# A change to a kernel

A Trainium2 kernel in raw Bass. Each change is traced through the code before it is run; then its result is given, and at the end why.

## The inputs

From the reference program:

~~~python
D_MODEL = 1024
BATCH = 1
SEQ = 256
DEPTH = 1
MOBA_HEAD_DIM = 64
MOBA_HEADS = (D_MODEL // 2) // MOBA_HEAD_DIM
MOBA_WIDTH = MOBA_HEADS * MOBA_HEAD_DIM
MOBA_BLOCK = 256
MOBA_TOPK = 3
Q_BLOCK = 128
GLA_HEADS = 4
GLA_VAL_DIM = (D_MODEL // 2) // GLA_HEADS
GLA_KEY_DIM = GLA_VAL_DIM // 2
GLA_VWIDTH = GLA_HEADS * GLA_VAL_DIM
GLA_KWIDTH = GLA_HEADS * GLA_KEY_DIM
GLA_GATE_RANK = 16
GLA_GATE_TAU = 16.0
GLA_CHUNK = 64
MIX_WIDTH = MOBA_WIDTH + GLA_VWIDTH
IN_COLS = 3 * MOBA_WIDTH + 2 * GLA_KWIDTH + 2 * GLA_VWIDTH + GLA_GATE_RANK
D_FF = 256 * ((8 * D_MODEL // 3 + 255) // 256)
CONV_WIDTH = 3
ROPE_THETA = 10000.0
EPS = 1e-6
MIX_WIDTH_2 = 256
CONV_K = 3
GMLP_GROUPS = 4
GMLP_CHUNK = 128
HEAD_DIM = 64
SB_HEADS = MIX_WIDTH_2 // HEAD_DIM
FOX_HEADS = MIX_WIDTH_2 // HEAD_DIM
N_BRANCH = 4
FFN_HIDDEN = -(-8 * D_MODEL // (3 * 256)) * 256
N_IN = sum(IN_SPLIT_SIZES)
_drawn_inputs = setup_inputs
def setup_inputs(seed=0):
    out = dict(first_inputs(seed))
    for name, value in second_inputs(seed + 1).items():
        if name != "x":
            out[name + "_2"] = value
    return out
def setup_inputs(seed=0):
    import zlib
    import numpy as np
    out = dict(_drawn_inputs(seed))
    spreads = {}
    factors = {'gla_norm_g': 4.744,
     'ffn_norm_g': 3.013,
     'conv_b': 3.082,
     'gmlp_ln_g_2': 5.066,
     'gmlp_ln_b_2': 22.05,
     'fox_q_norm_g_2': 7.994,
     'fox_k_norm_g_2': 8.0,
     'b_spatial_2': 2.783,
     'norm_ffn_g_2': 2.798}
    for name, (base, spread) in spreads.items():
        noise = np.random.default_rng([zlib.crc32(name.encode()), seed]).standard_normal(out[name].shape)
        drawn = base * np.exp(spread * noise) if base else spread * noise
        out[name] = __import__('jax').numpy.asarray(drawn.astype(out[name].dtype))
    for name, factor in factors.items():
        out[name] = (out[name] * factor).astype(out[name].dtype)
    return out
~~~

## The kernel

This version passes the check below. Parts that the changes do not touch are left out, as marked.

~~~python
from contextlib import ExitStack
import numpy as np
import concourse.bass as bass
from concourse import mybir
ALU = mybir.AluOpType
ACT = mybir.ActivationFunctionType
F32 = mybir.dt.float32
F32R = mybir.dt.float32r
AX_X = mybir.AxisListType.X
P = 128
T = 256
TT = T // P
D = 1024
# ... lines 14 to 16 left out
HD = 64
# ... lines 18 to 20 left out
GLA_H, GLA_K, GLA_V = 4, 64, 128
# ... lines 22 to 24 left out
FOX_H = 4
# ... lines 26 to 33 left out
VALUE_PAIRS = [("mv0", "mv1"), ("gv0", "gv1")]
# ... lines 35 to 76 left out
def build(nc, x_in, slabs_in, vec_in, cst_in, out):
    with ExitStack() as ctx:
# ... lines 79 to 87 left out
        yhi = sb("yhi", [P, KT, T], F32R)
        ylo = sb("ylo", [P, KT, T], F32R)
# ... lines 90 to 99 left out
        ps = ctx.enter_context(nc.psum_tensor("ps", [P, 8, 512], F32))
# ... lines 101 to 112 left out
        def C(at, n=128):
# ... lines 114 to 130 left out
        S = {}
        def s(name):
            if name not in S:
                S[name] = sem(name)
            return S[name]
        raw_full = [sem(f"raw_full{i}") for i in range(RAW)]
        hi_made = sem("hi_made")
        lo_made = sem("lo_made")
# ... lines 139 to 161 left out
        def tenant(name, bank, gives_back=1):
            filled, freed = sum(n > 0 for n in tenants[bank]), sum(tenants[bank])
            tenants[bank].append(gives_back)
            lease[name] = (bank, filled + 1, freed, gives_back)
        def bank(name):
            return ps[:, lease[name][0], :]
        def full(name):
            return bank_full[lease[name][0]], lease[name][1]
        def fills(name):
            return bank_full[lease[name][0]], 1
        def frees(name):
            return bank_free[lease[name][0]], 1
        def given_back(name):
            b, _, before, gives_back = lease[name]
            return bank_free[b], before + gives_back
        def part_given(name, n):
            b, _, before, _ = lease[name]
            return bank_free[b], before + n
        def take_bank(pe, name):
            b, _, n, _ = lease[name]
            if n:
                pe.wait_ge(bank_free[b], n)
# ... lines 184 to 190 left out
        for L in GLA_LEVELS:
            for par in range(2):
                tenant(f"lev{L}_{par}", (2, 5)[par] if L == 0 else 3 + par)
        tenant("go0", 4)
        tenant("go1", 3)
        for j in range(2):
            tenant(f"gs{j}", 4 - j)
# ... lines 198 to 205 stand in the diff
            tenant(f"n1_{q}", (2, 5, 6, 7, 3, 4)[q], 2 if q < 4 else 4)
        for tt in range(TT):
            tenant(f"rows1_0_{tt}", tt)
# ... lines 209 to 218 left out
        for q in range(6):
            tenant(f"n2_{q}", (4, 5, 6, 7, 2, 3)[q], 2 if q < 4 else 4)
        for n, b in (("v", 0), ("sv", 1), ("sq", 2), ("sk", 3), ("fq", 6), ("fk", 7), ("fv", 0), ("cc", 1), ("cx", 0),
                     ("cb", 1), ("u", 0)):
            tenant(n, b, 2 if n in ("fq", "fk") else 1)
        tenant("f", 4)
# ... lines 225 to 239 stand in the diff
        tenant("gm", 6)
        for m in range(4):
            for j in range(2):
                for c in range(2):
                    tenant(f"l{2 + j}_{m}_{c}", 4 + 2 * j + c)
            for n in range(N_BRANCH):
                tenant(f"br{m}_{n}", 4 + n)
# ... lines 247 to 299 left out
        def piece(at, *shape):
            n = int(np.prod(shape))
            assert at + n <= arena_w, (at, shape)
            v = arena[:, at:at + n]
            if len(shape) == 1:
                return v
            names = "abcd"[:len(shape)]
            return v.rearrange(f"p ({' '.join(names)}) -> p {' '.join(names)}", **dict(zip(names, shape)))
# ... lines 308 to 327 left out
        mv = piece(13568, TT, 2, 256)
        osq = [piece(512 * j, 2, T) for j in range(2)]
# ... lines 330 to 336 stand in the diff
        hid = [[piece(8192 + 1024 * j + 512 * k, 2, T) for j in range(2)] for k in range(2)]
        up = [[piece(4096 + 1024 * j + 512 * k, 2, T) for j in range(2)] for k in range(2)]
# ... lines 339 to 345 stand in the diff
        sv = piece(8192, TT, 256)
        fqp, fkp = piece(5632, FOX_H, T), piece(9216, FOX_H, T)
        fv = piece(10240, TT, 256)
        fz = piece(10752, T)
        uT, vt = piece(11264, 2, T), piece(11776, TT, 256)
        vn = piece(12288, TT, 256)
# ... lines 352 to 358 stand in the diff
        mh_all, ml_all = (t[:, :, :].rearrange("p k c -> p (k c)")[:, 0:1024].rearrange("p (a b) -> p a b", a=4)
                          for t in (smh, sml))
        def exact(at):
            return fixed[:, at - C_HEAD:at - C_HEAD + P]
        def pair_of(t, chunk):
            return t[:, chunk:chunk + 2, :].rearrange("p a b -> p (a b)")
        def small_half(t, j):
            return t[:, :, :].rearrange("p k c -> p (k c)")[:, 512 * j:512 * j + 512]
        stick_parts = [[pair_of(t, chunk)[:, 0:384] for t in (yhi, ylo)] for chunk in (2, 6)]
# ... lines 368 to 370 left out
        def small_parts(dst):
            small = V("small").rearrange("p (k c) -> p k c", k=KT)
            return [(dst[:, :, 0:GATE_RANK], small[:, :, 0:GATE_RANK]),
# ... lines 374 to 380 stand in the diff
            L = GLA_LEVELS[1 + i]
# ... lines 382 to 387 left out
        def _(sp):
# ... lines 389 to 396 left out
            for n in range(RAW, 4 * RAW):
                sp.wait_ge(lo_made, n - RAW + 1)
                pairs = [p for p in VALUE_PAIRS if IN1[n] in p]
# ... lines 400 to 417 left out
            with sp.Fori(4, NS // RAW) as i:
                for j in range(RAW):
                    sp.wait_ge(lo_made, i * RAW + (j + 1 - RAW))
                    sp.dma_start(raw[:, j, :], slabs_in[i * RAW + j]).then_inc(raw_full[j], 16)
            for n in range(NS // RAW * RAW, NS):
                sp.wait_ge(lo_made, n - RAW + 1)
# ... lines 424 to 428 left out
            for last in range(2):
                cols = slice(D // 2 + last * D // 4, D // 2 + (last + 1) * D // 4)
                sp.wait_ge(s("h_made"), 16 + last)
                sp.dma_start(out[P:T, cols], h[:, 1, cols]).then_inc(s("out_sent"), 16)
# ... lines 433 to 504 left out
        def _(act):
# ... lines 506 to 520 left out
            def first_root(tt, total, bias):
                me.step(act, act.activation(stat(0, 6 + 2 * tt), total, ACT.Ln, bias=bias))
                act.activation(norm_scale(0, tt), stat(0, 6 + 2 * tt), ACT.Exp, scale=-0.5).then_inc(s("rstd_made"), 1)
            def first_turned():
                for kt in range(0, KT, 2):
                    act.wait_ge(*full(f"n0_{kt // 2}"))
# ... lines 527 to 536 left out
            def tile_turned(n, tt):
                for kt in range(KT):
                    name, k = turned_at(n, tt, kt)
                    if k == 0:
                        act.wait_ge(*full(name))
                    act.activation(xhi[:, kt, tt * P:(tt + 1) * P], bank(name)[:, k * P:(k + 1) * P], ACT.Copy,
                                   scale=V(f"ng{n}")[:, kt:kt + 1]).then_inc(s("xhi_made"), 1)
            def rows_out(n, i, tt):
                name = f"rows{n}_{i}_{tt}"
                act.wait_ge(*full(name))
                act.activation(rows_of[n][i][:, tt, :], bank(name)[:, 0:256], ACT.Copy).then_inc(*frees(name))
            def evacuate(name, dst, func=ACT.Copy, scale=1.0):
                act.wait_ge(*full(name))
# ... lines 550 to 552 left out
                return act.activation(dst, src, func, scale=scale).then_inc(*frees(name))
# ... lines 554 to 559 left out
            act.activation(row_half(hiw[:, 0, :], 0), row_half(raw[:, 0, :], 0), ACT.Copy).then_inc(s("half_hi"), 1)
            act.wait_ge(raw_full[0], 16)
            act.activation(row_half(hiw[:, 0, :], 1), row_half(raw[:, 0, :], 1), ACT.Copy).then_inc(hi_made, 1)
# ... lines 563 to 566 left out
            act.wait_ge(*full("z"))
            for c in range(2):
                act.activation(zb[:, c, :], bank("z")[:, c * T:(c + 1) * T], ACT.Identity,
                               bias=V("bgate")[:, c:c + 1]).then_inc(*frees("z"))
# ... lines 571 to 575 left out
            def decay(i):
                act.wait_ge(*((s("level_diff"), i) if i else (s("first_diff"), 1)))
                act.activation(Dl[i % 2], Dl[i % 2], ACT.Exp, scale=1.0 / GATE_TAU).then_inc(s("decay"), 1)
            def diag01():
                for par in range(2):
                    act.wait_ge(*full(f"lev128_{par}"))
                    act.activation(Aoff[:, par], bank(f"lev128_{par}")[:, 0:256].rearrange(
                        "p (a b) -> p a b", a=2), ACT.Copy).then_inc(*frees(f"lev128_{par}"))
            def softmax_head(hh, pre, pex):
                act.wait_ge(s("max_made"), hh + 1)
                c = 48 + 8 * (hh % 2)
                if hh >= 2:
                    act.wait_ge(*full(turned_name(hh - 2)))
                act.activation(pex[hh % 2][:, 0:128], bank(f"{pre}{hh % 8}")[:, 0:128], ACT.Exp, scale=SCALE,
                               bias=st[:, c:c + 1], accum_out=st[:, c + 2:c + 3]).then_inc(s("exp_made"), 1)
                act.activation(pex[hh % 2][:, 128:384], bank(f"{pre}{hh % 8}")[:, 128:384], ACT.Exp, scale=SCALE,
                               bias=st[:, c + 1:c + 2], accum_out=st[:, c + 3:c + 4])\
                   .then_inc(*frees(f"{pre}{hh % 8}"))
            def turned_name(hh):
                return f"mt{hh}" if hh < 8 else f"ft{hh - 8}"
# ... lines 596 to 607 stand in the diff
                               scale=1.0 / GLA_V, bias=eps).then_inc(*frees(f"gs{j}"))
            def gla_root(j):
                act.wait_ge(*given_back(f"gs{j}"))
                act.activation(orr[j], orr[j], ACT.Exp, scale=-0.5).then_inc(s("o_rstd"), 1)
            def gla_hi(j):
                act.wait_ge(s("gy_made"), j + 1)
                act.activation(yhi[:, 4 + 2 * j:6 + 2 * j, :], orr[j], ACT.Copy).then_inc(s("gy_hi"), 1)
# ... lines 615 to 620 left out
            for k in range(2, 12):
# ... lines 622 to 632 left out
                if k == 10:
                    for j in range(2):
                        act.wait_ge(*full(f"go{j}"))
# ... lines 636 to 648 left out
                        gla_root(j)
                if k >= 6:
# ... lines 651 to 658 stand in the diff
            tables("natural_log_exp_and_others")
            gla_hi(1)
            rnd(14)
# ... lines 662 to 671 stand in the diff
            square(1, 0, 0)
            for tt in range(TT):
# ... lines 674 to 679 left out
            def ffn_step(k, f, i=None):
                splits = ffn_splits(k, f)
                par = f % 2
                for j in range(2):
                    for n in splits[j]:
                        rnd(n, i)
                    if i is None and f == 0 and j == 0:
                        act.wait_ge(*hidden_full(k, 0, 0))
                        act.activation((hid if k == "ffn1" else up)[0][0], ps[:, 4, :].rearrange("p (a b) -> p a b", a=2),
                                       ACT.Copy).then_inc(hidden_free(k, 0, 0)[0], 1)
# ... lines 690 to 726 left out
            def y_high(k, f, i=None):
# ... lines 728 to 734 left out
                act.activation(yhi[:, 2 * par:2 * par + 2, :].rearrange("p a b -> p (a b)"), gt[par],
                               ACT.Copy).then_inc(s(f"g_hi_{k}"), 1)
# ... lines 737 to 776 left out
            def y_hi(k, chunk, src, wait):
                act.wait_ge(*wait)
                act.activation(yhi[:, chunk:chunk + 2, :], src, ACT.Copy).then_inc(s(f"y_hi{k}"), 1)
            def stick_a(i):
# ... lines 781 to 783 left out
                me.step(act, act.activation(ea[i % 2], zs[i % 2], ACT.Abs))
                me.step(act, act.activation(ea[i % 2], ea[i % 2], ACT.Exp, scale=-1.0))
# ... lines 786 to 794 stand in the diff
                act.activation(fsq[j], src.rearrange("p (a b) -> p a b", a=2), ACT.Square)
                act.activation(small_half(smh, j), src, ACT.Square).then_inc(s("f_sq"), 1)
            def fox_norms():
                for j, n in enumerate(("fqs", "fks")):
                    act.wait_ge(*full(n))
                    act.activation(frs[j], bank(n).rearrange("p (a b) -> p a b", a=2), ACT.Ln,
                                   scale=1.0 / HD, bias=eps).then_inc(*frees(n))
                    act.wait_ge(*given_back(n))
                    act.activation(frs[j], frs[j], ACT.Exp, scale=-0.5).then_inc(s("f_rstd"), 1)
# ... lines 804 to 809 left out
            for k in range(19):
# ... lines 811 to 813 left out
                if k == 4:
                    act.wait_ge(*full("f"))
                    act.activation(fz, bank("f")[:, 0:T], ACT.Identity, bias=V("bf")).then_inc(*frees("f"))
# ... lines 817 to 822 left out
                rnd(b2 + k + 3)
                if k == 8:
# ... lines 825 to 832 stand in the diff
                        act.activation(yv[:, c, :], xc[:, c, :], ACT.Copy,
                                       scale=V("wc2")[:, 4 + c:5 + c]).then_inc(s("yv_tap"), 1)
                if k == 15:
                    y_hi("a", 0, yv, (s("ya_made"), 1))
                if 11 <= k <= 14:
# ... lines 838 to 845 stand in the diff
                    act.activation(uT, uT, ACT.Gelu_apprx_tanh)
                    for tt in range(TT):
# ... lines 848 to 858 left out
            for m in range(4):
# ... lines 860 to 872 left out
                act.activation(merged(smh, m), macc[m % 2], ACT.Copy).then_inc(s("merged_hi"), 1)
# ... lines 874 to 885 left out
        def _(dve):
            me = Chain("dve_step")
            def res(n, i=None):
                dve.wait_ge(hi_made, n + 1 if i is None else n + 1 + 6 * i)
                dve.tensor_tensor(low[:, n % SPLIT, :], raw[:, n % RAW, :], hiw[:, n % SPLIT, :].bitcast(F32),
                                  ALU.subtract).then_inc(lo_made, 1)
            def first_level_diff():
# ... lines 893 to 896 left out
                dve.tensor_tensor(early, mid, g_early, ALU.subtract).then_inc(s("first_diff"), 1)
# ... lines 898 to 909 left out
            def first_turned():
                for kt in range(KT):
                    if kt % 2:
                        dve.wait_ge(s("odd_made"), kt // 2 + 1)
                    dve.scalar_tensor_tensor(
                        out=xlo[:, kt, :], in0=bank(f"n0_{kt // 2}")[:, kt % 2 * T:(kt % 2 + 1) * T],
                        scalar=V("ng0")[:, kt:kt + 1], in1=xhi[:, kt, :].bitcast(F32), op0=ALU.mult,
                        op1=ALU.subtract).then_inc(*frees(f"n0_{kt // 2}"))
# ... lines 918 to 1010 left out
            for half, (high, low_half) in enumerate((((s("half_hi"), 1), (s("half_lo"), 1)), ((hi_made, 1), (lo_made, 1)))):
# ... lines 1012 to 1018 left out
                dve.tensor_tensor(row_half(low[:, 0, :], half), row_half(raw[:, 0, :], half),
                                  row_half(hiw[:, 0, :], half).bitcast(F32), ALU.subtract).then_inc(*low_half)
            dve.wait_ge(*full("tok"))
            dve.tensor_copy(token_scale, bank("tok")[:, 0:T]).then_inc(*frees("tok"))
            dve.wait_ge(*given_back("tok"))
            dve.wait_ge(*full("gg"))
            dve.tensor_tensor(ggT[0:GATE_RANK, :], bank("gg")[0:GATE_RANK, 0:T], token_scale[0:GATE_RANK, :],
                              ALU.mult).then_inc(*frees("gg"))
# ... lines 1027 to 1044 left out
            def level_scores(L):
                n = MASKED_LEVELS.index(L)
                m = C(C_LEV + 128 * n)
                for par in range(2):
                    dve.wait_ge(*full(f"lev{L}_{par}"))
# ... lines 1050 to 1063 left out
                    ins.then_inc(*frees(f"lev{L}_{par}"))
            def rope(i, name, dst):
# ... lines 1066 to 1070 left out
                dve.tensor_tensor(dst, dst, mrot, ALU.subtract).then_inc(s("roped"), 1)
# ... lines 1072 to 1074 left out
            def masked_max(hh, name):
                dve.wait_ge(*full(name))
# ... lines 1077 to 1084 left out
            def probs(hh, name, pex):
# ... lines 1086 to 1088 left out
                me.step(dve, dve.reciprocal(st[:, c + 4:c + 6], st[:, c + 2:c + 4]))
                dve.tensor_scalar(pex[hh % 2][:, 0:128], pex[hh % 2][:, 0:128], st[:, c + 4:c + 5], None, ALU.mult)
# ... lines 1091 to 1100 stand in the diff
                part, low_part = (pair_of(t, 4 + 2 * j) for t in (yhi, ylo))
                full_squares = osq[j].rearrange("p a b -> p (a b)")
                me.step(dve, dve.tensor_copy(part, full_squares))
                dve.tensor_tensor(low_part, full_squares, part.bitcast(F32), ALU.subtract).then_inc(s("o_sq_split"), 1)
# ... lines 1105 to 1115 left out
            def gla_lo(j):
                dve.wait_ge(s("gy_hi"), j + 1)
                dve.tensor_tensor(ylo[:, 4 + 2 * j:6 + 2 * j, :], orr[j], yhi[:, 4 + 2 * j:6 + 2 * j, :].bitcast(F32),
                                  ALU.subtract).then_inc(s("gy_lo"), 1)
            for k in range(1, 12):
# ... lines 1121 to 1135 left out
                    rope_after(k)
                if k == 7:
# ... lines 1138 to 1145 stand in the diff
                    rope_after(k)
            for j in range(2):
# ... lines 1148 to 1150 left out
            dve.tensor_copy(yhi[:, 4:6, :], orr[0]).then_inc(s("gy_hi"), 1)
            gla_lo(0)
            gla_gated(1)
            masked_max(7, "ms7")
            gla_lo(1)
# ... lines 1156 to 1163 stand in the diff
            res(first_ffn + 1)
            res(first_ffn + 2)
# ... lines 1166 to 1220 left out
            def y_low(k, f, i=None):
                par = f % 2
                dve.wait_ge(s(f"g_hi_{k}"), f + 1 if i is None else f + 1 + 2 * i)
                dve.tensor_tensor(ylo[:, 2 * par:2 * par + 2, :].rearrange("p a b -> p (a b)"), gt[par],
                                  yhi[:, 2 * par:2 * par + 2, :].rearrange("p a b -> p (a b)").bitcast(F32),
                                  ALU.subtract).then_inc(s(f"g_lo_{k}"), 1)
# ... lines 1227 to 1298 left out
            def stick_soft(i):
# ... lines 1300 to 1302 left out
                part, low_part = stick_parts[i % 2]
# ... lines 1304 to 1363 left out
            def spatial_gate():
                dve.wait_ge(*full("gm"))
# ... lines 1366 to 1371 left out
                ins.then_inc(*frees("gm"))
                dve.wait_ge(*given_back("gm"))
                dve.tensor_tensor(vt, vt, uT, ALU.mult).then_inc(s("yb_made"), 1)
            def gate_sum(name, c, dst):
                dve.wait_ge(*full(f"{name}_{c}"))
                dve.tensor_reduce(dst, bank(f"{name}_{c}").rearrange("p (a b) -> p b a", a=2), AX_X, ALU.add)\
                   .then_inc(*frees(f"{name}_{c}"))
            dve.memset(onesT, 1.0)
            for k in range(19):
# ... lines 1381 to 1390 left out
                if k == 8:
                    dve.wait_ge(*given_back("cc"))
                    dve.wait_ge(*full("cx"))
                    dve.tensor_tensor(xc, two("cx"), cc, ALU.mult).then_inc(*frees("cx"))
# ... lines 1395 to 1404 left out
                    fox_square_low(k - 5)
# ... lines 1406 to 1421 stand in the diff
                    spatial_gate()
# ... lines 1423 to 1428 left out
            for m in range(4):
# ... lines 1430 to 1434 left out
                for n in range(N_BRANCH):
# ... lines 1436 to 1443 left out
                    dve.wait_ge(*full(f"br{m}_{n}"))
# ... lines 1445 to 1447 left out
                    dve.tensor_tensor(dst, bank(f"br{m}_{n}"), gate, ALU.mult).then_inc(*frees(f"br{m}_{n}"))
# ... lines 1449 to 1458 left out
                dve.tensor_tensor(merged(sml, m), macc[m % 2],
                                  merged(smh, m).bitcast(F32), ALU.subtract).then_inc(s("merged_lo"), 1)
# ... lines 1461 to 1477 left out
        def _(pe):
# ... lines 1479 to 1481 left out
            def first_turn():
# ... lines 1483 to 1486 left out
                for tt in range(TT):
                    pe.wait_ge(s(f"x{tt}_in"), 16)
                    for kt in range(KT):
                        o = bank(f"n0_{kt // 2}")[:, kt % 2 * T + tt * P:kt % 2 * T + (tt + 1) * P]
                        mm = pe.transpose(o, h[:, tt, kt * P:(kt + 1) * P], ident)
                        if tt == TT - 1 and kt % 2:
                            mm.then_inc(*fills(f"n0_{kt // 2}"))
# ... lines 1494 to 1684 left out
            def first_product():
                o, cols = bank("gg")[:, 0:T], slice(0, 128)
# ... lines 1687 to 1692 left out
            def first_product_low():
# ... lines 1694 to 1696 left out
                mm.then_inc(*fills("gg"))
            def out_quarter(n, q, chunks, yh, yl, acc, first, last, js=(0, 1)):
                hi, lo = slab_views(n, 2)
                tt, nh = q // 2, q % 2
                for j in js:
                    mm = three(acc, yh[:, chunks[j], tt * P:(tt + 1) * P], yl[:, chunks[j], tt * P:(tt + 1) * P],
                               hi[:, j, nh * 512:(nh + 1) * 512], lo[:, j, nh * 512:(nh + 1) * 512],
                               first and j == 0, last and j == 1)
                if last and q < 3:
                    mm.then_inc(s("quarter_out"), 1)
                return mm
# ... lines 1708 to 1715 left out
            first_slab(bank("gq"), AT[("in1", "gq")]).then_inc(*fills("gq"))
# ... lines 1717 to 1722 left out
            mm.then_inc(*fills("z"))
            take_bank(pe, "gk")
            pe.wait_ge(hi_made, AT[("in1", "gk")] + 1)
            feature_major_late(bank("gk"), AT[("in1", "gk")]).then_inc(*fills("gk"))
            def level(L):
# ... lines 1728 to 1749 left out
                for par in range(2):
                    last[par].then_inc(*fills(f"lev{L}_{par}"))
            pe.wait_ge(s("cst_rest_in"), 16)
            def softmax_scores(p):
                pair = [(bank(f"ms{i}"), slice(64 * (i % 2), 64 * (i % 2) + 64)) for i in (2 * p, 2 * p + 1)]
# ... lines 1755 to 1759 left out
                for i, (o, r) in enumerate(pair):
                    pe.matmul(o[:, P:3 * P], qT[r, p, P:T], kT[r, p, :], start=True, stop=True)\
                      .then_inc(*fills(f"ms{2 * p + i}"))
            def turn_probs(hh, name, pex):
                take_bank(pe, name)
                pe.wait_ge(s("probs_made"), hh + 1)
                for j in range(3):
                    mm = pe.transpose(bank(name)[:, j * P:(j + 1) * P], pex[hh % 2][:, j * P:(j + 1) * P], ident)
# ... lines 1768 to 1783 stand in the diff
                    take_bank(pe, name)
                cols = slice((hh % 2) * GLA_V, (hh % 2 + 1) * GLA_V)
                par, c = hh % 2, hh // 2
                pe.matmul(bank(name)[:, o:o + P], gv[:, 0, hh // 2, cols], Adiag[:, par, 2 * c, :], start=True, stop=True)
                pe.matmul(bank(name)[:, o + P:o + T], gv[:, 0, hh // 2, cols], Aoff[:, par, c, :], start=True, stop=False)
                mm = pe.matmul(bank(name)[:, o + P:o + T], gv[:, 1, hh // 2, cols], Adiag[:, par, 2 * c + 1, :],
                               start=False, stop=True)
                if hh % 2:
                    mm.then_inc(*fills(name))
            def gla_sums(j):
# ... lines 1794 to 1797 left out
                pe.matmul(bank(f"gs{j}"), exact(C_ONE), pair_of(ylo, 4 + 2 * j), start=False, stop=True)\
                  .then_inc(*fills(f"gs{j}"))
            for k in range(2, 12):
# ... lines 1801 to 1817 left out
                    softmax_scores((k - 5) // 2)
                for L in levels_after.get(k, []):
# ... lines 1820 to 1829 stand in the diff
                if c == 0:
# ... lines 1831 to 1837 stand in the diff
                out_slab(s_, (2 * k, 2 * k + 1), yhi, ylo, [bank(f"w1_{q}") for q in range(4)], c == 0, False)\
                    .then_inc(proj_used["out1"], 1)
# ... lines 1840 to 1863 stand in the diff
                n = AT[(k, f"g{f}")]
                for j in range(parts):
# ... lines 1866 to 1868 left out
                    up_made = feature_major_wide(wide_hidden(j), n + j, (lo_made, halves_made))
                    up_made.then_inc(hidden_full(k, f, j)[0], 1)
            def last_up():
                n = AT[("ffn1", f"v{FF - 1}")]
                pe.wait_ge(*hidden_free("ffn1", FF - 1, 1, done=False))
                pe.wait_ge(lo_made, n + 1)
# ... lines 1875 to 1881 left out
            def ffn_up_first(k):
# ... lines 1883 to 1891 left out
                feature_major_wide(wide_hidden(1), n, (lo_made, n + 1), back).then_inc(hidden_full(k, 0, 1)[0], 1)
            def ffn_down(k, f, i=None, stops=()):
# ... lines 1894 to 1898 left out
                pe.wait_ge(lo_made, n + 1 if i is None else n + 1 + 6 * i)
# ... lines 1900 to 1925 left out
            def ffn_down_last(k):
# ... lines 1927 to 1929 left out
                pe.wait_ge(lo_made, n + 1)
# ... lines 1931 to 1939 left out
            def ffn_down_last_two(k):
                for tt in range(TT):
                    for f in (FF - 2, FF - 1):
                        n, par = AT[(k, f"d{f}")], f % 2
                        pe.wait_ge(s(f"g_lo_{k}"), f + 1)
                        pe.wait_ge(lo_made, n + 1)
# ... lines 1946 to 1953 left out
            def stick_scores(p):
                pair = [(bank(f"ss{i}"), slice(64 * (i % 2), 64 * (i % 2) + 64)) for i in (2 * p, 2 * p + 1)]
# ... lines 1956 to 1960 left out
                for i, (o, r) in enumerate(pair):
                    pe.matmul(o[:, T:T + P], skT[r, p, P:T], sqT[r, p, P:T], start=True, stop=True)\
                      .then_inc(*fills(f"ss{2 * p + i}"))
            def stick_sums(i):
                name = f"sr{i}"
                take_bank(pe, name)
                pe.wait_ge(s("stick_split"), i + 1)
                for n, part in enumerate(stick_parts[i % 2]):
                    pe.matmul(bank(name)[:, 0:3 * P], exact(C_SUF), part, start=n == 0, stop=False)
# ... lines 1970 to 1979 stand in the diff
                pe.wait_ge(*given_back("fk"))
                pe.wait_ge(s("forget_made"), 1)
                o = bank(name)
# ... lines 1983 to 1993 stand in the diff
                pe.wait_ge(s("f_sq_low"), j + 1)
                pe.matmul(bank(name), exact(C_HEAD), small_half(smh, j), start=True, stop=False)
                pe.matmul(bank(name), exact(C_HEAD), small_half(sml, j), start=False, stop=True)\
                  .then_inc(*fills(name))
            def spatial_gate():
                take_bank(pe, "gm")
                pe.wait_ge(s("v_normed"), 1)
                wsp = V("wsp").rearrange("p (a b) -> p a b", a=4)
                for g in range(4):
                    r = slice(64 * (g % 2), 64 * (g % 2) + 64)
                    for c in range(2):
                        at = (g // 2) * T + c * P
                        mm = pe.matmul(bank("gm")[r, at:at + P], vn[:, c, g * 64:(g + 1) * 64], wsp[:, g, :],
                                       start=True, stop=True)
                mm.then_inc(*fills("gm"))
            for k, name in enumerate(IN2 + EARLY):
                how = token_major if name == "fv" else feature_major
                if k == 0:
# ... lines 2012 to 2014 left out
                    value_tile("sv", 0, ("high",), False)
                    value_tile("v", 0, ("second",))
                    value_tile("sv", 0, ("second",), False, range(0, KT // 2))
                    turn_tile(2, 1)
                    value_tile("sv", 0, ("second",), False, range(KT // 2, KT))
                    value_tile("v", 1, ("both",), False)
                    value_tile("sv", 0, ("low",))
                    value_tile("v", 1, ("second",)).then_inc(*fills("v"))
                elif k == 1:
                    value_tile("sv", 1, ("both", "second")).then_inc(*fills("sv"))
# ... lines 2025 to 2028 left out
                if k == 3:
                    small_product("f", slice(16, 144))
                if k == 8:
                    for j in range(2):
# ... lines 2033 to 2050 stand in the diff
                n = AT[("mix2", f"o{m}")]
                if m == 0:
                    for q in range(4):
                        take_bank(pe, f"w2_{q}")
                pe.wait_ge(s("merged_lo"), m + 1)
                pe.wait_ge(lo_made, n + 1)
# ... lines 2057 to 2059 left out
            def mix_out_last_two():
                a, b = (AT[("mix2", f"o{m}")] for m in (2, 3))
                def part(m, q, js=(0, 1)):
                    return out_quarter(AT[("mix2", f"o{m}")], q, (2 * (m % 2), 2 * (m % 2) + 1), mh_all, ml_all,
                                       bank(f"w2_{q}"), False, m == 3, js)
                pe.wait_ge(s("merged_lo"), 3)
                pe.wait_ge(lo_made, a + 1)
# ... lines 2067 to 2070 left out
                pe.wait_ge(lo_made, b + 1)
                for q in range(3):
                    part(3, q)
                part(2, 3, (1,)).then_inc(proj_used["mix2"], 1)
                part(3, 3).then_inc(proj_used["mix2"], 1)
            for m in range(4):
                for j in range(2):
                    gate_slab("mix2", f"l{2 + j}_{m}")
                n_ = AT[("mix2", f"m{m}")]
# ... lines 2080 to 2087 stand in the diff
                    for c in range(2):
                        for k in range(2):
                            c_ = slice(c * P, (c + 1) * P)
                            mm = three(bank(f"br{m}_{n}")[:, c * T:(c + 1) * T], hi[:, n, k, c_], lo[:, n, k, c_],
                                       yhi[:, 2 * n + k, :], ylo[:, 2 * n + k, :], k == 0, k == 1)
                    mm.then_inc(*fills(f"br{m}_{n}"))
# ... lines 2094 to 2128 left out
def columns(w, at, n=SLAB_W):
# ... lines 2130 to 2206 left out
~~~

## The check

Each version is built for the chip and then run in the instruction-level simulator with its race detector on. The run must end, and the outputs must be finite and agree with the reference within bounds. A version can fail by a data race, a semaphore race, a deadlock, NaN or inf, wrong values, a read of memory that it has not written, or a refusal by the build. The simulator fills memory that was never written with NaN and refuses most reads of bytes that still belong to an earlier tile.

## Change 1, to the kernel above

~~~diff
--- before.py
+++ after.py
@@ -198,8 +198,8 @@
         for hh in range(MOBA_H):
             tenant(f"ms{hh}", 2 if hh % 2 else 5)
             tenant(f"mt{hh}", 6)
-            if hh % 2 == 0:
-                tenant(f"mo{hh // 2}", 5 if hh == 6 else 7)
+            if hh % 4 == 0:
+                tenant(f"mo{hh // 4}", 7, 2 if hh else 1)
         for q in range(4):
             tenant(f"w1_{q}", OUT1_BANKS[q], 0)
         for q in range(6):
@@ -225,15 +225,13 @@
         for hh in range(4):
             tenant(f"ss{hh}", 2 + hh % 2)
             tenant(f"sr{hh}", 5)
-            if hh % 2 == 0:
-                tenant(f"so{hh // 2}", 4)
+        tenant("so", 4)
         tenant("fqs", 2)
         tenant("fks", 3)
         for hh in range(FOX_H):
             tenant(f"fs{hh}", 2 + hh % 2)
             tenant(f"ft{hh}", 5)
-            if hh % 2 == 0:
-                tenant(f"fo{hh // 2}", 7)
+        tenant("fo", 7)
         for i, n in enumerate(EARLY):
             for c in range(2):
                 tenant(f"{n}_{c}", (1, 4, 0)[(2 * i + c) % 3])
@@ -330,7 +328,7 @@
         og = [piece(1024 + 512 * j, 2, T) for j in range(2)]
         orr = [G, gqT]
         pex1 = [piece(2048 + 384 * j, 384) for j in range(2)]
-        pt1 = [piece(3584 + 384 * j, 384) for j in range(2)]
+        pt1 = [piece(at, 384) for at in (3584, 3968, 10496, 11008)]
         yb = [piece(4096 + 1024 * j, 4, T) for j in range(2)]
         sil = [piece(6144 + 512 * j, 512) for j in range(2)]
         gt = [piece(7168 + 512 * j, 512) for j in range(2)]
@@ -339,7 +337,8 @@
         sg = piece(0, 2, KT, T)
         cc, xc, yv = (piece(4096 + 512 * j, 2, T) for j in range(3))
         cbT = piece(7168, 2, T)
-        zs, ea, Lt, wt = ([piece(at + 384 * j, 384) for j in range(2)] for at in (0, 768, 1536, 2304))
+        zs, ea, Lt = ([piece(at + 384 * j, 384) for j in range(2)] for at in (0, 768, 1536))
+        wt = [piece(at, 384) for at in (2304, 2688, 8704, 14592)]
         fsq = [piece(3072 + 512 * j, 2, T) for j in range(2)]
         sgl = [piece(4096 + 1024 * j, 2, 512) for j in range(2)]
         sqT, skT = piece(7168, 2, T), piece(7680, 2, T)
@@ -352,7 +351,7 @@
         frs = [piece(12800, 2, T), piece(13312, 2, T)]
         lsa, lse = piece(13824, T), piece(14080, T)
         pex2 = [piece(12800 + 384 * j, 384) for j in range(2)]
-        pt2 = [piece(13568 + 384 * j, 384) for j in range(2)]
+        pt2 = [piece(at, 384) for at in (13568, 13952, 8704, 14592)]
         macc = [piece(6144 + 512 * j, 512) for j in range(2)]
         mtmp = [piece(12800 + 512 * j, 512) for j in range(2)]
         onesT = piece(14336, T)
@@ -374,7 +373,7 @@
                     (dst[:, :, GATE_RANK:].rearrange("p k (a b) -> p k a b", a=4)[:, :, :, 0:2],
                      small[:, :, GATE_RANK:].rearrange("p k (a b) -> p k a b", a=4))]
         def pv_done(hh):
-            return full(f"mo{hh // 2}" if hh < 8 else f"fo{(hh - 8) // 2}")
+            return full(f"mo{hh // 4}")
         def row_half(t, half):
             return t[:, half * SLAB // 2:(half + 1) * SLAB // 2]
         def level_halves(t, i):
@@ -596,12 +595,17 @@
             def turned_probs(hh, pt):
                 name = turned_name(hh)
                 act.wait_ge(*full(name))
-                if hh % 8 >= 2:
-                    act.wait_ge(*pv_done(hh - 2))
-                act.activation(pt[hh % 2], bank(name)[:, 0:384], ACT.Copy).then_inc(*frees(name))
-            def head_out(name, chunk):
+                if 4 <= hh < 8:
+                    act.wait_ge(*pv_done(hh - 4))
+                act.activation(pt[hh % 4], bank(name)[:, 0:384], ACT.Copy).then_inc(*frees(name))
+            def heads_out(name, chunk, pairs=range(2)):
                 act.wait_ge(*full(name))
-                act.activation(yhi[:, chunk, :], bank(name)[:, 0:T], ACT.Copy).then_inc(s("head_hi"), 1)
+                for p in pairs:
+                    act.activation(yhi[:, chunk + p, :], bank(name)[:, p * T:(p + 1) * T], ACT.Copy)\
+                       .then_inc(s("head_hi"), 1)
+            def four_heads_out(name, chunk):
+                act.wait_ge(*full(name))
+                act.activation(pair_of(yhi, chunk), bank(name), ACT.Copy).then_inc(s("head_hi"), 1)
             def gla_log(j):
                 act.wait_ge(*full(f"gs{j}"))
                 act.activation(orr[j], bank(f"gs{j}").rearrange("p (a b) -> p a b", a=2), ACT.Ln,
@@ -651,8 +655,8 @@
                     turned_probs(k - 6, pt1)
                 if k >= 5:
                     softmax_head(k - 5, "ms", pex1)
-                if k in (8, 10):
-                    head_out(f"mo{(k - 8) // 2}", (k - 8) // 2)
+                if k == 10:
+                    four_heads_out("mo0", 0)
             act.wait_ge(*given_back("gr1"))
             tables("silu_and_others")
             act.activation(grT, grT, ACT.Silu).then_inc(s("silu_gates"), 1)
@@ -662,10 +666,9 @@
             softmax_head(7, "ms", pex1)
             turned_probs(6, pt1)
             rnd(15)
-            head_out("mo2", 2)
             turned_probs(7, pt1)
             rnd(16)
-            head_out("mo3", 3)
+            heads_out("mo1", 2)
             tables("silu_and_others")
             first_ffn = AT[("ffn1", "g0")]
             act.wait_ge(s("vec_rest_in"), 16)
@@ -786,9 +789,7 @@
                 act.activation(ea[i % 2], ea[i % 2], ACT.Ln, bias=1.0).then_inc(s("stick_ln"), 1)
             def stick_b(i):
                 act.wait_ge(*given_back(f"sr{i}"))
-                if i >= 2:
-                    act.wait_ge(*full("so0"))
-                act.activation(wt[i % 2], zs[i % 2], ACT.Exp).then_inc(s("stick_w"), 1)
+                act.activation(wt[i], zs[i % 2], ACT.Exp).then_inc(s("stick_w"), 1)
             def fox_square(j):
                 act.wait_ge(*full(("fq", "fk")[j]))
                 src = bank(("fq", "fk")[j])
@@ -825,8 +826,8 @@
                     fox_norms()
                 if k == 6:
                     forget_gates()
-                if k in (7, 9):
-                    head_out(f"so{(k - 7) // 2}", 4 + (k - 7) // 2)
+                if k == 9:
+                    four_heads_out("so", 4)
                 if k == 8:
                     act.wait_ge(*given_back("cx"))
                     for c in range(2):
@@ -838,8 +839,8 @@
                     turned_probs(8 + k - 11, pt2)
                 if 10 <= k <= 13:
                     softmax_head(8 + k - 10, "fs", pex2)
-                if k in (13, 15):
-                    head_out(f"fo{(k - 13) // 2}", 6 + (k - 13) // 2)
+                if k == 15:
+                    four_heads_out("fo", 6)
                 if k == 15:
                     act.wait_ge(*given_back("v"))
                     act.wait_ge(*given_back("u"))
@@ -1091,10 +1092,16 @@
                 dve.tensor_scalar(pex[hh % 2][:, 128:384], pex[hh % 2][:, 128:384], st[:, c + 5:c + 6], None,
                                   ALU.mult).then_inc(s("probs_made"), 1)
             head_outs = [0]
-            def head_lo(name, chunk):
+            def heads_low(name, chunk):
+                for p in range(2):
+                    head_outs[0] += 1
+                    dve.wait_ge(s("head_hi"), head_outs[0])
+                    dve.tensor_tensor(ylo[:, chunk + p, :], bank(name)[:, p * T:(p + 1) * T],
+                                      yhi[:, chunk + p, :].bitcast(F32), ALU.subtract).then_inc(*frees(name))
+            def four_heads_low(name, chunk):
                 head_outs[0] += 1
                 dve.wait_ge(s("head_hi"), head_outs[0])
-                dve.tensor_tensor(ylo[:, chunk, :], bank(name)[:, 0:T], yhi[:, chunk, :].bitcast(F32),
+                dve.tensor_tensor(pair_of(ylo, chunk), bank(name), pair_of(yhi, chunk).bitcast(F32),
                                   ALU.subtract).then_inc(*frees(name))
             def gla_square_parts(j):
                 dve.wait_ge(s("o_sq"), j + 1)
@@ -1138,8 +1145,8 @@
                     probs(2, "ms2", pex1)
                 if k < 11:
                     res(k + 3)
-                if k in (8, 10):
-                    head_lo(f"mo{(k - 8) // 2}", (k - 8) // 2)
+                if k == 10:
+                    four_heads_low("mo0", 0)
                 if k >= 5 and k != 7:
                     probs(k - 5, f"ms{k - 5}", pex1)
                 if k in (5, 6):
@@ -1156,8 +1163,7 @@
             res(14)
             probs(7, "ms7", pex1)
             res(15)
-            head_lo("mo2", 2)
-            head_lo("mo3", 3)
+            heads_low("mo1", 2)
             res(16)
             first_ffn = AT[("ffn1", "g0")]
             norm(1, (proj_used["out1"], 4))
@@ -1406,16 +1412,16 @@
                 if k == 8:
                     for j in range(2):
                         fox_normed(j)
-                if k in (7, 9):
-                    head_lo(f"so{(k - 7) // 2}", 4 + (k - 7) // 2)
+                if k == 9:
+                    four_heads_low("so", 4)
                 if k == 7:
                     forget_sums()
                 if k == 15:
                     y_lo("a", 0, yv)
                 if 10 <= k <= 13:
                     probs(8 + k - 10, f"fs{k - 10}", pex2)
-                if k in (13, 15):
-                    head_lo(f"fo{(k - 13) // 2}", 6 + (k - 13) // 2)
+                if k == 15:
+                    four_heads_low("fo", 6)
                 if k == 16:
                     layer_norm_sums()
                 if k == 18:
@@ -1768,16 +1774,19 @@
                 mm.then_inc(*fills(name))
             def values(name, heads):
                 take_bank(pe, name)
-                for par, (pt, v0, v1) in enumerate(heads):
-                    pe.matmul(bank(name)[64 * par:64 * par + 64, 0:T], v0, pt[:, 0:T], start=True, stop=False)
-                for par, (pt, v0, v1) in enumerate(heads):
-                    mm = pe.matmul(bank(name)[64 * par:64 * par + 64, P:T], v1, pt[:, T:T + P], start=False, stop=True)
+                for p in range(2):
+                    o = bank(name)[:, p * T:(p + 1) * T]
+                    pair = heads[2 * p:2 * p + 2]
+                    for par, (pt, v0, v1) in enumerate(pair):
+                        pe.matmul(o[64 * par:64 * par + 64, 0:T], v0, pt[:, 0:T], start=True, stop=False)
+                    for par, (pt, v0, v1) in enumerate(pair):
+                        mm = pe.matmul(o[64 * par:64 * par + 64, P:T], v1, pt[:, T:T + P], start=False, stop=True)
                 mm.then_inc(*fills(name))
-            def moba_values(p):
-                for i in (2 * p, 2 * p + 1):
+            def moba_values(quad):
+                for i in range(4 * quad, 4 * quad + 4):
                     pe.wait_ge(*given_back(f"mt{i}"))
-                cols = [slice((i % 4) * HD, (i % 4 + 1) * HD) for i in (2 * p, 2 * p + 1)]
-                values(f"mo{p}", [(pt1[j], mv[:, 0, p // 2, cols[j]], mv[:, 1, p // 2, cols[j]]) for j in range(2)])
+                cols = [slice(i * HD, (i + 1) * HD) for i in range(4)]
+                values(f"mo{quad}", [(pt1[i], mv[:, 0, quad, cols[i]], mv[:, 1, quad, cols[i]]) for i in range(4)])
             def gla_values(hh):
                 name, o = f"go{hh // 2}", hh % 2 * T
                 if hh % 2 == 0:
@@ -1820,10 +1829,10 @@
                     level(L)
                 if k >= 6:
                     turn_probs(k - 6, f"mt{k - 6}", pex1)
-                if k in (8, 10):
+                if k == 10:
                     for name_ in VALUE_PAIRS[0]:
                         pe.wait_ge(*given_back(name_))
-                    moba_values((k - 8) // 2)
+                    moba_values(0)
             def out_1(c):
                 n = OUT1[c]
                 k, s_ = int(n[1:]), AT[("out1", n)]
@@ -1831,7 +1840,7 @@
                     for q in range(4):
                         take_bank(pe, f"w1_{q}")
                 if k < 2:
-                    pe.wait_ge(*given_back(f"mo{2 * k + 1}"))
+                    pe.wait_ge(*given_back(f"mo{k}"))
                 else:
                     pe.wait_ge(s("gy_lo"), k - 1)
                 pe.wait_ge(lo_made, s_ + 1)
@@ -1840,24 +1849,26 @@
             def out_1_last_two():
                 a, b = (AT[("out1", n)] for n in OUT1[2:])
                 chunks = {AT[("out1", n)]: (2 * int(n[1:]), 2 * int(n[1:]) + 1) for n in OUT1[2:]}
-                def part(n, q):
-                    return out_quarter(n, q, chunks[n], yhi, ylo, bank(f"w1_{q}"), False, n == b)
+                def part(n, q, js=(0, 1)):
+                    return out_quarter(n, q, chunks[n], yhi, ylo, bank(f"w1_{q}"), False, n == b and js[-1] == 1, js)
                 pe.wait_ge(s("gy_lo"), 2)
                 pe.wait_ge(lo_made, a + 1)
                 part(a, 0)
                 turn_probs(7, "mt7", pex1)
                 part(a, 1)
-                moba_values(3)
+                moba_values(1)
                 part(a, 2)
-                pe.wait_ge(*given_back("mo3"))
                 pe.wait_ge(lo_made, b + 1)
-                for q in range(3):
+                pe.wait_ge(*part_given("mo1", 1))
+                part(b, 0, (0,))
+                pe.wait_ge(*given_back("mo1"))
+                part(b, 0, (1,))
+                for q in range(1, 3):
                     part(b, q)
                 part(a, 3).then_inc(proj_used["out1"], 1)
                 part(b, 3).then_inc(proj_used["out1"], 1)
             out_1(0)
             turn_probs(6, "mt6", pex1)
-            moba_values(2)
             out_1(1)
             out_1_last_two()
             def ffn_up(k, f, i=None, parts=2):
@@ -1970,10 +1981,10 @@
                 for n, part in enumerate(stick_parts[i % 2]):
                     mm = pe.matmul(bank(name)[:, P:2 * P], exact(C_ONE), part[:, 2 * P:3 * P], start=False, stop=n == 1)
                 mm.then_inc(*fills(name))
-            def stick_values(p):
-                pe.wait_ge(s("stick_w"), 2 * p + 2)
-                cols = [slice(i * HD, (i + 1) * HD) for i in (2 * p, 2 * p + 1)]
-                values(f"so{p}", [(wt[j], sv[:, 0, cols[j]], sv[:, 1, cols[j]]) for j in range(2)])
+            def stick_values():
+                pe.wait_ge(s("stick_w"), 4)
+                cols = [slice(i * HD, (i + 1) * HD) for i in range(4)]
+                values("so", [(wt[i], sv[:, 0, cols[i]], sv[:, 1, cols[i]]) for i in range(4)])
             def fox_scores(i):
                 name = f"fs{i}"
                 take_bank(pe, name)
@@ -1983,11 +1994,11 @@
                 pe.matmul(o[:, 0:P], fqp[:, i, 0:P], fkp[:, i, 0:P], start=True, stop=True)
                 mm = pe.matmul(o[:, P:3 * P], fqp[:, i, P:T], fkp[:, i, :], start=True, stop=True)
                 mm.then_inc(*fills(name))
-            def fox_values(p):
-                for i in (2 * p, 2 * p + 1):
+            def fox_values():
+                for i in range(FOX_H):
                     pe.wait_ge(*given_back(f"ft{i}"))
-                cols = [slice(i * HD, (i + 1) * HD) for i in (2 * p, 2 * p + 1)]
-                values(f"fo{p}", [(pt2[j], fv[:, 0, cols[j]], fv[:, 1, cols[j]]) for j in range(2)])
+                cols = [slice(i * HD, (i + 1) * HD) for i in range(FOX_H)]
+                values("fo", [(pt2[i], fv[:, 0, cols[i]], fv[:, 1, cols[i]]) for i in range(FOX_H)])
             def fox_norm(j):
                 name = ("fqs", "fks")[j]
                 take_bank(pe, name)
@@ -2033,18 +2044,18 @@
                         fox_norm(j)
                 if k in (4, 6):
                     stick_scores((k - 4) // 2)
-                if k in (7, 9):
+                if k == 9:
                     pe.wait_ge(*given_back("sv"))
-                    stick_values((k - 7) // 2)
+                    stick_values()
                 if 5 <= k <= 8:
                     stick_sums(k - 5)
                 if 10 <= k <= 13:
                     fox_scores(k - 10)
                 if 11 <= k <= 14:
                     turn_probs(8 + k - 11, f"ft{k - 11}", pex2)
-                if k in (13, 15):
+                if k == 15:
                     pe.wait_ge(*given_back("fv"))
-                    fox_values((k - 13) // 2)
+                    fox_values()
                 if k == 18:
                     spatial_gate()
             def mix_out(m):
@@ -2080,8 +2091,8 @@
                 pe.wait_ge(lo_made, n_ + 1)
                 if m == 0:
                     pe.wait_ge(s("y_lo"), 2)
-                    pe.wait_ge(*given_back("so1"))
-                    pe.wait_ge(*given_back("fo1"))
+                    pe.wait_ge(*given_back("so"))
+                    pe.wait_ge(*given_back("fo"))
                 hi, lo = [t[:, n_ % SPLIT, :].rearrange("p (n k c) -> p n k c", n=4, k=2) for t in (hiw, low)]
                 for n in range(N_BRANCH):
                     take_bank(pe, f"br{m}_{n}")
~~~

### Trace

**Step 1. Hunks in order.**
- Tenants: `mo0` (one give-back) and `mo1` (two) both lie in bank 7. `mo2`/`mo3` go, and bank 5 loses `mo3`.
- `so` (bank 4) and `fo` (bank 7) become single tenants.
- `pt1` becomes four pieces: 3584, 3968, 10496, 11008.
- `wt` becomes four: 2304, 2688, 8704, 14592. `pt2` becomes 13568, 13952, 8704, 14592.
- `pv_done` names `mo{hh//4}`.
- ACT: `turned_probs` indexes by `hh % 4` and waits for `pv_done` only for hh 4 to 7. `heads_out` and `four_heads_out` are new. `stick_b` loses its `so0` wait.
- ACT and DVE call sites move to k = 10, 9, 15 and the tail. DVE gets `heads_low` and `four_heads_low`.
- PE: `values` fills a whole bank with four heads; `moba_values(quad)`, `stick_values()` and `fox_values()` follow.
- `out_1` waits on `mo{k}`. `out_1_last_two` splits `part(b, 0)` by `js`.
- The branch products wait on `so` and `fo`.

**Step 2. Lease counts.** `lease` holds earlier fills and give-backs. If the earlier give-backs of bank 7 are F, `mo0` takes at F and is given back at F+1; `mo1` takes at F+1 and is given back at F+3. `four_heads_low("mo0")` increments once and `heads_low("mo1")` twice, so the totals agree. `so` and `fo` each give back once. Bank 5 loses one fill and one free together. `OUT1_BANKS` is not printed.

**Step 3. `values` in PSUM.** For p=0, `o` is columns 0:256. Par 0 writes partitions 0–63 and par 1 writes 64–127, each with `start=True`, then P:T accumulates. Does p=1's `start=True` spoil p=0? The Trainium skill's PSUM page says a first matmul clears bits over the whole bank in the quadrants written, but not data. Both p=0 second matmuls are issued before p=1 starts, and matmuls complete in program order, so nothing later adds into 0:256. Within a pair the quadrants differ. The bank holds 512 fp32, which fits exactly, and the last matmul's `fills` covers all eight.

**Step 4. Shapes and heads.** `pair_of(yhi, 0)` is [128, 512], matching `bank(name)`. Columns 0:256 go to chunk 0, heads 0 and 1; columns 256:512 go to chunk 1, heads 2 and 3. Quad 1 uses `mv[:, 0, 1, cols[i]]` with `pt1[0..3]`, written by hh 4 to 7. The old index `p // 2` gives the same values. DVE's `tensor_tensor` takes one PSUM input and one SBUF input, which is legal.

**Step 5. MoBA loop, ordering and deadlock.** ACT `turned_probs(0..3)` run at k=6..9 without `pv_done` waits, into four distinct pieces. At k=10 PE does `turn_probs(4)`, then `moba_values(0)` after mt0..mt3 are given back at ACT k=6..9. ACT k=10 does `turned_probs(4)`, which waits full `mt4` and full `mo0`. Both are issued on PE without needing mt4 given back, so there is no cycle. Then come `softmax_head(5)` and `four_heads_out`. DVE's `four_heads_low` stands where `head_lo("mo1")` stood, before `probs(5)`. ACT's `softmax_head(5)` needs `max_made` 6; that `masked_max` call is among omitted lines, but the relative position is unaltered.

**Step 6. Tail.** PE runs `out_1(0)`, `turn_probs(6)`, `out_1(1)`, `part(a,0)`, `turn_probs(7)`, `part(a,1)`, `moba_values(1)`. The last needs mt7 given back by ACT `turned_probs(7)`, which needs full `mt7` (already issued) and full `mo0`. ACT's `rnd(15)` precedes it, as before. `rnd(16)` precedes `heads_out("mo1")`, as it preceded `head_out("mo3")`; its slot waits are not printed. If b is `o1`, as the `mo1` waits require, then `out_1(1)` takes the `gy_lo` branch and no early wait on `mo1` arises.

**Step 7. Quarter flags.** `part(b, 0, (0,))` gives last False and no increment. `part(b, 0, (1,))` gives last True and one `quarter_out`. Quarters 1 and 2 increment once each, quarter 3 not. The total stays three. The first piece reads chunk 2, whose low half is `mo1`'s first give-back, waited through `part_given("mo1", 1)`; DVE waited for the high half first.

**Step 8. `head_hi` counts.** ACT increments: mo0→1, mo1→2 and 3, so→4, fo→5. DVE waits for 1, 2, 3, 4, 5. All increments come from ACT in order. It matches.

**Step 9. Two readers of bank 7.** After `heads_out` raises `head_hi` to 2, DVE reads bank 7 columns 0:256 while ACT may read 256:512. Is that a bank conflict? The PSUM page says two engines on one bank and quadrant collide on silicon, read against read included, and nothing printed orders these two reads. No memory location is shared: both only read, at disjoint columns. Whether the detector counts read pairs is not stated. In the starting kernel, `tile_turned` raises `xhi_made` per 128-column slice, and the n1 tenants are given back in 2 or 4 parts, which suggests the same slice-by-slice overlap; DVE's side is omitted. This stays open as the one printed hazard.

**Step 10. `wt` and `pt2`.** `sv` is 8192–8704 and `fkp` begins at 9216, so 8704–9088 falls between. `onesT` ends at 14592, so 14592–14976 follows it. `arena_w` is omitted, so whether 14976 passes the `piece` assertion is undecided. `pt2[2]` shares bytes with `wt[2]`: it is written at ACT k=13 after full `ft2`, whose transposes PE issues after `stick_values` at k=9. Matmul order on PE closes that write after read; the same holds for index 3 at k=14. The dropped `so0` wait guarded reuse of `wt[i % 2]`, and four distinct pieces replace it. `hid` also covers 8704, but its ffn1 use ends before this phase.

**Step 11. `pt1` new pieces.** 10496–10880 and 11008–11392 lie above `hid` (which ends at 10240) and below `mv` (13568). The stage-one pieces there are in omitted lines, so no overlap can be shown. For reuse by hh 6 and 7, full `mo0` proves that `moba_values(0)` has read them.

**Step 12. Stick and fox.** `stick_values` at k=9 waits `stick_w` 4, the count the second old pair waited for at the same k. `so` is freed by DVE at k=9 and `fo` at k=15. `fox_values` at k=15 waits for ft0..ft3, given back by ACT k=11..14. The outputs go to chunks 4–5 and 6–7. `stick_parts` uses chunks 2–3 and 6–7, and full `fo` comes after the stick sums on PE. The branch waits cover both tenants.

**Step 13. Weighing.** Counts, leases, flags and reuse close. The hidden arena pieces, `arena_w` and the paired reads of bank 7 remain. The riskiest new access is `pt2[2]` over `wt[2]`, closed by `act.wait_ge(*full(name))` with PE order. The likeliest failure would be a bank conflict in `heads_low` beside `heads_out`. The forecast is a pass.

Verdict before the run: it passes the check (chance of passing: 68 in 100).

### Result

The version failed with a data race.

~~~text
PsumBankConflict: PSUM bank conflict (core 0): DVE READ(ps) and the earlier Activation READ(ps) both use PSUM bank 7, partitions 0-31, and nothing orders them: the earlier instruction is Activation instruction #89 and engine DVE is only synchronized with Activation instructions through #88.
Prior Instruction I-442 : ACT Activation out=[dt.float32r@yhi_set+768:[[2048, 128], [1, 256]]] in=[dt.float32@ps_set+3840:[[4096, 128], [1, 256]], 0, 1, 0] func=ActivationFunctionType.Copy  update:S[head_hi]++1
Current Instruction I-1532 : DVE TensorTensor wait:S[head_hi]>=2 out=[dt.float32r@ylo_set+512:[[2048, 128], [1, 256]]] in=[dt.float32@ps_set+3584:[[4096, 128], [1, 256]], dt.float32@yhi_set+512:[[2048, 128], [1, 256]]] op=AluOpType.subtract  update:S[bank_free7]++1
~~~

## Trying a fix

Step 9 found it. Activation #89 (I-442, columns 256:512, the third `head_hi`) and DVE I-1532 (columns 0:256, `head_hi` >= 2) both read bank 7. Counting one head pair per wait in `heads_low` leaves them unordered; DVE must wait for both copies.

~~~diff
--- before.py
+++ after.py
@@ -1094,7 +1094,7 @@
             head_outs = [0]
             def heads_low(name, chunk):
+                head_outs[0] += 2
+                dve.wait_ge(s("head_hi"), head_outs[0])
                 for p in range(2):
-                    head_outs[0] += 1
-                    dve.wait_ge(s("head_hi"), head_outs[0])
                     dve.tensor_tensor(ylo[:, chunk + p, :], bank(name)[:, p * T:(p + 1) * T],
                                       yhi[:, chunk + p, :].bitcast(F32), ALU.subtract).then_inc(*frees(name))
~~~

DVE now waits for `head_hi` 3 before its first read of `mo1`, so both Activation reads of bank 7 are over. The totals stay 3 here, then 4 and 5, and the two give-backs still serve `part_given`. Activation's copies wait only for full `mo1`, so no cycle arises. What remains is a second fault behind the first: the pieces at 10496, 11008, 8704 and 14592 may meet tenants in left-out lines. That is the smaller risk. Chance of passing: 82 in 100.

The patched version passed the check.

The pass confirms that waiting for both increments before the first subtraction cures the conflict, though the version was not run on a chip. The arena pieces that the forecast feared, a guess at left-out lines, brought no failure. `mo1` stays packed in bank 7, and both give-backs remain for `part_given("mo1", 1)`. The patch gives up the overlap of DVE's p = 0 subtraction with ACT's p = 1 copy, an overlap that one bank does not allow. The printed code shows no second place to mend.

## Why change 1 failed

The rule that decides the case is in the Trainium skill's PSUM page: two engines on one bank and 32-partition quadrant collide, read against read included, whatever the columns. By that page a chip would be harmed when the reads overlap: an error and mostly wrong read data.

Before the change, `mo2` lay in bank 7 and `mo3` in bank 5, so DVE's subtraction for one could run beside ACT's copy of the other, in different banks. `mo0` stays safe because `four_heads_out` copies its bank in one instruction before DVE is released.

The trace in hindsight. Step 9 reached the exact pair and then did not decide it. It stated the read-against-read rule and said "nothing printed orders these two reads", but set against that "No memory location is shared" and left the hazard "open". Distinct columns could not excuse the pair; the result shows that the check counts such a conflict as a data race. Step 9 also leaned on `tile_turned` and its multiple give-backs to suggest that such overlap passes, though DVE's side of that code was not shown; that was a guess.

Step 8 gave the numbers needed, 2 and 3 for `mo1`, and its counts do match; matching counts alone do not show which reads are ordered. Step 9 did ask which ACT instruction may still run when DVE passes 2, and that question shows the conflict.

Step 13 named this bank conflict as the likeliest failure, yet ranked `pt2[2]` over `wt[2]` as the riskiest access and forecast a pass over a printed violation. The questions that steps 10 and 11 left open about `arena_w` and the hidden pieces did no harm: the patched version keeps those pieces and passed.

To carry over. When several outputs are packed into one PSUM bank and evacuated piecewise by two engines, check that no semaphore value lets the second engine access a quadrant of that bank while the first may still access the same quadrant of it; disjoint columns, and reads on both sides, do not make it safe.
